# A change to a kernel

A Trainium2 kernel in Tile for eight cores. Each change is traced through the code before it is run; then its result is given, and at the end why.

## The inputs

From the reference program:

~~~python
D_MODEL = 1024
BATCH = 1
SEQ = 512
DEPTH = 1
MEM_LEN = 256
ATT_HEADS = 16
ATT_KV_HEADS = 4
ATT_HEAD_DIM = 64
WINDOW = 128
HG_HEADS = 8
HG_DK = 128
HG_DV = D_MODEL // HG_HEADS
HG_CHUNK = 64
X_HEADS = 4
X_HEAD_DIM = D_MODEL // X_HEADS
N_GROUPS = 4
EXPERTS_PER_GROUP = 8
N_EXPERTS = N_GROUPS * EXPERTS_PER_GROUP
TOP_K = 2
EXPERT_FF = 512
EPS = 1e-6
NEG_BIG = -1e30
F_FLOOR = 1e-30
ATT_Q = ATT_HEADS * ATT_HEAD_DIM
ATT_KV = ATT_KV_HEADS * ATT_HEAD_DIM
HG_K = HG_HEADS * HG_DK
HG_V = HG_HEADS * HG_DV
IN_WIDTHS = (ATT_Q, ATT_KV, ATT_KV, HG_K, HG_K, HG_V, HG_V, D_MODEL, D_MODEL)
P_IN = ATT_Q + 2 * ATT_KV + 2 * HG_K + 2 * HG_V + 2 * D_MODEL
kernel_name = "hybrid_swa_sink_hgrn2_gated_merge_hier_moe"
_drawn_inputs = setup_float32
def setup_float32(seed: int = 0) -> dict:
    key = jax.random.key(0)
    ks = jax.random.split(key, 20)
    n = jax.random.normal
    D = D_MODEL
    return {
        "x": n(ks[0], (BATCH, SEQ, D), jnp.float32),
        "mem": n(ks[1], (BATCH, MEM_LEN, D), jnp.float32),
        "mix_norm": 1.0 + 0.05 * n(ks[2], (DEPTH, D), jnp.float32),
        "w_in": n(ks[3], (DEPTH, D, P_IN), jnp.float32) * D ** -0.5,
        "b_in": 0.02 * n(ks[4], (DEPTH, P_IN), jnp.float32),
        "attn_sinks": 0.5 * n(ks[5], (DEPTH, ATT_HEADS), jnp.float32),
        "hg_lb_logits": 0.5 * n(ks[6], (DEPTH, HG_K), jnp.float32),
        "hg_out_norm": 1.0 + 0.05 * n(ks[7], (DEPTH, HG_DV), jnp.float32),
        "w_out": n(ks[8], (DEPTH, D, D), jnp.float32) * D ** -0.5,
        "cross_norm": 1.0 + 0.05 * n(ks[9], (DEPTH, D), jnp.float32),
        "mem_norm": 1.0 + 0.05 * n(ks[10], (D,), jnp.float32),
        "w_cq": n(ks[11], (DEPTH, D, D), jnp.float32) * D ** -0.5,
        "w_ckv": n(ks[12], (DEPTH, D, 2 * D), jnp.float32) * D ** -0.5,
        "w_co": n(ks[13], (DEPTH, D, D), jnp.float32) * D ** -0.5,
        "ffn_norm": 1.0 + 0.05 * n(ks[14], (DEPTH, D), jnp.float32),
        "w_router": n(ks[15], (DEPTH, D, N_GROUPS + N_EXPERTS), jnp.float32) * D ** -0.5,
        "b_router": 0.01 * n(ks[16], (DEPTH, N_GROUPS + N_EXPERTS), jnp.float32),
        "w_gate_up": n(ks[17], (DEPTH, N_EXPERTS, D, 2 * EXPERT_FF), jnp.float32) * D ** -0.5,
        "w_down": n(ks[18], (DEPTH, N_EXPERTS, EXPERT_FF, D), jnp.float32) * EXPERT_FF ** -0.5,
        "final_norm": 1.0 + 0.05 * n(ks[19], (D,), jnp.float32),
    }
def setup_float32(seed=0):
    import zlib
    import numpy as np
    out = dict(_drawn_inputs(seed))
    spreads = {}
    factors = {'attn_sinks': 8.0,
     'cross_norm': 3.005,
     'mem_norm': 2.872,
     'ffn_norm': 2.717,
     'b_router': 6.891}
    for name, (base, spread) in spreads.items():
        noise = np.random.default_rng([zlib.crc32(name.encode()), seed]).standard_normal(out[name].shape)
        drawn = base * np.exp(spread * noise) if base else spread * noise
        out[name] = __import__('jax').numpy.asarray(drawn.astype(out[name].dtype))
    for name, factor in factors.items():
        out[name] = (out[name] * factor).astype(out[name].dtype)
    return out
def setup_inputs():
    return {k: jnp.asarray(v).astype(jnp.bfloat16) for k, v in setup_float32(0).items()}
~~~

## The kernel

This version passes the check below. Parts that the changes do not touch are left out, as marked.

~~~python
from concourse import mybir
import concourse.bass as bass
DBG = None
BF = mybir.dt.bfloat16
F32 = mybir.dt.float32
FR = mybir.dt.float32r
I32 = mybir.dt.int32
ACTF = mybir.ActivationFunctionType
OP = mybir.AluOpType
AX = mybir.AxisListType
GROUPS = [list(range(8))]
def input_shard_spec():
    return {}
def kernel(tc, ins, outs):
    nc = tc.nc
    V, A, T, G = nc.vector, nc.scalar, nc.tensor, nc.gpsimd
    out = outs[0]
    A.preload_act_table_set("natural_log_exp_and_others")
    def dbg(name, ap, off=0):
        if DBG and name in DBG:
            n = 1
            for s in ap.shape[1:]:
                n *= s
            G.dma_start(out=DBG[name][0:ap.shape[0], off:off + n], in_=ap)
    Pp = tc.sbuf_pool(name="persist", bufs=1)
    P = Pp.__enter__()
    ps_pool = tc.psum_pool(name="psum", bufs=8)
    PS = ps_pool.__enter__()
    cnt = [0]
    def psum(dt=F32, shape=(128, 512)):
        cnt[0] += 1
        return PS.tile(list(shape), dt, name="ps%d" % cnt[0], tag="ps")
    wz = P.tile([128, 512], BF, name="wz")
    V.memset(wz[:], 0.0)
    def warm(n, after=None):
        p = psum()
        if after is None:
            for _ in range(n):
                T.matmul(p[:], lhsT=wz[:, 0:128], rhs=wz[:], start=True, stop=True)
        else:
            with tc.issue_after(after.ins):
                for _ in range(n):
                    T.matmul(p[:], lhsT=wz[:, 0:128], rhs=wz[:], start=True, stop=True)
    EAp = tc.sbuf_pool(name="early_a", bufs=1)
    EA = EAp.__enter__()
    EMp = tc.sbuf_pool(name="early_m", bufs=1, side="right", reuse_waits="tile")
    EM = EMp.__enter__()
    EXp = tc.sbuf_pool(name="early_x", bufs=1, side="right")
    EX = EXp.__enter__()
    xt = [EX.tile([128, 1024], BF, name="xt%d" % i) for i in range(4)]
    for i in range(4):
        (nc.sync if i % 2 == 0 else nc.scalar).dma_start(out=xt[i][:], in_=ins["x"][0, i * 128:(i + 1) * 128, :])
    rowm = EX.tile([8, 128], BF, name="rowm")
    nc.scalar.dma_start(out=rowm[:], in_=ins["mix_norm"][0].rearrange("(k p) -> k p", p=128))
    rows = EX.tile([8, 128], BF, name="rows")
# ... lines 56 to 58 left out
    rows2 = EA.tile([25, 128], BF, name="rows2")
    for j, ap in enumerate([ins["cross_norm"][0], ins["ffn_norm"][0], ins["mem_norm"]]):
        G.dma_start(out=rows2[j * 8:(j + 1) * 8, :], in_=ap.rearrange("(k p) -> k p", p=128))
    G.dma_start(out=rows2[24:25, :], in_=ins["hg_out_norm"][0:1, :])
    win_k = ins["w_in"][0].rearrange("(k p) f -> p k f", p=128)
    wb = {}
    for m in [1, 0, 2, "kv", "qa", 3, 4, 5]:
        t = EA.tile([128, 8, 128], BF, name="wb%s" % m)
# ... lines 67 to 78 left out
    sinkb = P.tile([128, 2], BF, name="sinkb")
    nc.sync.dma_start(out=sinkb[:], in_=ins["attn_sinks"][0:1, bass.ds(pid * 2, 2)].to_broadcast([128, 2]))
    memt = EM.tile([128, 2, 1024], BF, name="memt")
    nc.sync.dma_start(out=memt[:], in_=ins["mem"][0].rearrange("(m p) f -> p m f", p=128))
    wckv = EM.tile([128, 8, 2, 128], BF, name="wckv")
# ... lines 84 to 86 left out
    xown = P.tile([64, 1024], BF, name="xown")
    nc.sync.dma_start(out=xown[:], in_=ins["x"][0][bass.ds(pid * 64, 64), :])
    wrt = P.tile([128, 8, 36], BF, name="wrt")
    nc.sync.dma_start(out=wrt[:], in_=ins["w_router"][0].rearrange("(k p) f -> p k f", p=128))
    brt = P.tile([128, 36], BF, name="brt")
    nc.sync.dma_start(out=brt[:], in_=ins["b_router"][0:1, :].to_broadcast([128, 36]))
    fnb = P.tile([128, 512], BF, name="fnb")
    for i in range(2):
        nc.sync.dma_start(out=fnb[i * 64:(i + 1) * 64, :], in_=ins["final_norm"].rearrange("(a f) -> a f", a=2)[i:i + 1, :].to_broadcast([64, 512]))
    wgu = []
    def load_gu(pool, g):
        t = pool.tile([128, 8, 1024], BF, name="wgu%d" % g)
        v = ins["w_gate_up"][0][bass.ds(pid + g * 8, 1)].rearrange("e (k p) f -> p (e k) f", p=128)
        for u in range(4):
            d = nc.sync.dma_start(out=t[:, u * 2:u * 2 + 2, :], in_=v[:, u * 2:u * 2 + 2, :])
            if g:
                tc.add_manual_dep(d.ins, vsrc_i.ins.name, mybir.DependencyInfo(mybir.DependencyClass.Sync, mybir.DependencyReason.DATA), reason="loads behind the exchange")
        wgu.append(t)
    load_gu(P, 0)
    wd_view = [ins["w_down"][0][bass.ds(pid + g * 8, 1)].rearrange("e (k p) f -> p (e k) f", p=128) for g in range(4)]
    eps = P.tile([128, 1], F32, name="eps")
    V.memset(eps[:], 1e-6)
    idf = P.tile([128, 128], F32, name="idf")
    G.memset(idf[:], 0.0)
    G.affine_select(out=idf[:], in_=idf[:], pattern=[[-1, 128]], compare_op=OP.not_equal, fill=1.0, base=0, channel_multiplier=1)
    idb = P.tile([128, 128], BF, name="idb")
    V.tensor_copy(idb[:], idf[:])
    idr = P.tile([128, 128], FR, name="idr")
    G.tensor_copy(idr[:], idf[:])
    onesb = P.tile([128, 128], F32, name="onesf")
    G.memset(onesb[:], 1.0)
    onesr = P.tile([128, 128], FR, name="onesr")
    G.tensor_copy(onesr[:], onesb[:])
    shf = P.tile([128, 128], FR, name="shf")
# ... lines 121 to 123 left out
    def cast_w(m):
        w = wb[m]
        wr = EA.tile([128, 8, 128], FR, name="wr%s" % m, tag="wr", bufs=3)
        G.tensor_copy(wr[:, 0:4], w[:, 0:4])
        G.tensor_copy(wr[:, 4:8], w[:, 4:8])
        wrs[m] = wr
    warm(18)
    ss = EX.tile([128, 4], F32, name="ss")
    rs = EX.tile([128, 4], F32, name="rs")
    xT = EA.tile([128, 8, 512], FR, name="xT")
    dgs = []
    for i in range(4):
        junk = EX.tile([128, 1024], BF, name="junk%d" % i, tag="junk", bufs=2)
# ... lines 137 to 142 left out
        dg = EX.tile([128, 2, 128], BF, name="dg%d" % i)
# ... lines 144 to 148 left out
    vf = P.tile([128, 5, 8], F32, name="vf")
    V.tensor_copy(vf[:, 0, :], prow[:, 0:8])
    bf_ = P.tile([128, 8], F32, name="bf")
    nbf = P.tile([128, 8], F32, name="nbf")
# ... lines 153 to 167 left out
    EB = EBp.__enter__()
    def f512(name, dt=F32, tag=None, bufs=None):
        if tag:
            return EB.tile([128, 512], dt, name=name, tag=tag, bufs=bufs)
        return EB.tile([128, 512], dt, name=name)
    def proj(m):
        cast_w(m)
        wr = wrs[m]
        p = psum()
        for k in range(8):
            T.matmul(p[:], lhsT=wr[:, k, :], rhs=xT[:, k, :], start=k == 0, stop=k == 7)
        return p
# ... lines 180 to 183 left out
    L = f512("L")
# ... lines 185 to 187 left out
    B = f512("B")
    for j in range(4):
        sl = slice(j * 128, (j + 1) * 128)
# ... lines 191 to 207 left out
    sink = P.tile([128, 2], F32, name="sink")
# ... lines 209 to 211 left out
    kR = EB.tile([64, 512], FR, name="kR", tag="gt", bufs=4)
# ... lines 213 to 217 left out
    mss = EB.tile([128, 2], F32, name="mss")
    mrs = EB.tile([128, 2], F32, name="mrs")
    for i in range(2):
        junk = EB.tile([128, 1024], BF, name="mjunk%d" % i, tag="gt", bufs=4)
# ... lines 222 to 224 left out
    mg = EB.tile([128, 2, 8, 256], BF, name="mg")
    for u in range(2):
# ... lines 227 to 230 left out
        mgf = EB.tile([128, 4, 256], F32, name="mgf%d" % u, tag="mgf", bufs=1)
# ... lines 232 to 236 left out
    maskb = P.tile([128, 256], BF, name="maskb")
    G.memset(maskb[:], 0.0)
    G.affine_select(out=maskb[:, 0:128], in_=maskb[:, 0:128], pattern=[[1, 128]], compare_op=OP.is_ge, fill=-1e30, base=-1, channel_multiplier=-1)
    G.affine_select(out=maskb[:, 128:256], in_=maskb[:, 128:256], pattern=[[-1, 128]], compare_op=OP.is_ge, fill=-1e30, base=0, channel_multiplier=1)
# ... lines 241 to 252 left out
    va = EB.tile([128, 2, 4, 128], FR, name="va")
    zr = EB.tile([128, 256], F32, name="zr", tag="kd", bufs=2)
# ... lines 255 to 262 left out
    EAp.__exit__(None, None, None)
    Mp = tc.sbuf_pool(name="tw", bufs=1, reuse_waits="tile")
    M = Mp.__enter__()
    wt3 = []
    for nm in ("w_out", "w_cq", "w_co"):
        t = M.tile([128, 8, 1024], BF, name=nm)
# ... lines 269 to 275 left out
    nBl = EB.tile([128, 4], F32, name="nBl")
# ... lines 277 to 279 left out
        sl = slice(j * 128, (j + 1) * 128)
# ... lines 281 to 283 left out
    kd = EB.tile([128, 384], FR, name="kd", tag="kd", bufs=2)
    V.tensor_tensor(kd[:], kk[:, 0:384], Xk[:, 0:384], OP.mult)
    sc = EB.tile([128, 4, 2, 256], FR, name="sc")
    am = EB.tile([128, 2, 4], F32, name="am")
    nam = EB.tile([128, 2, 4], F32, name="nam")
    es = EB.tile([128, 2, 4], F32, name="es")
    den = EB.tile([128, 2, 4], F32, name="den")
    def scores(u):
        ph = [psum(), psum()]
        for n in (2 * u, 2 * u + 1):
# ... lines 294 to 302 left out
        us = slice(2 * u, 2 * u + 2)
# ... lines 304 to 319 left out
    def attend(u):
        for n in (2 * u, 2 * u + 1):
            p = psum()
            for h in range(2):
                dg = EB.tile([128, 128], FR, name="pd%d%d" % (n, h), tag="pd", bufs=4)
# ... lines 325 to 342 left out
    def level(h):
        nb = 256 // h
        Bv = B[:].rearrange("p (b u) -> p b u", u=2 * h)
        D = f512("D%d" % h, tag="D", bufs=2)
# ... lines 347 to 349 left out
        X = f512("X%d" % h, tag="X", bufs=2)
# ... lines 351 to 353 left out
        Z = f512("Z%d" % h, FR if h == 8 else F32, tag="Z", bufs=3)
# ... lines 355 to 374 left out
    kdt = EB.tile([128, 384], FR, name="kdt", tag="kd", bufs=2)
# ... lines 376 to 394 left out
        sl = slice(j * 128, (j + 1) * 128)
        T.matmul(pu[:, sl], lhsT=kdt[:, sl], rhs=vtok[:, sl], start=True, stop=True)
    for j in range(3):
        sl = slice(j * 128, (j + 1) * 128)
        S = EB.tile([128, 128], FR, name="S%d" % j)
# ... lines 400 to 407 left out
    D = f512("Dl", tag="D", bufs=2)
# ... lines 409 to 412 left out
    Xb = f512("Xb", tag="X", bufs=2)
    A.activation(Xb[:], D[:], ACTF.Exp, scale=-1.0)
    Zk = f512("Zk", FR, tag="Z", bufs=3)
    V.tensor_tensor(Zk[:], kk[:], Xa[:], OP.mult)
# ... lines 417 to 420 left out
    m8f = EB.tile([128, 128], F32, name="m8f")
# ... lines 422 to 424 left out
    G.affine_select(out=m8v, in_=m8v, pattern=[[-16, 8], [0, 16]], compare_op=OP.is_ge, fill=0.0, base=0, channel_multiplier=1)
    G.affine_select(out=m8v, in_=m8v, pattern=[[16, 8], [0, 16]], compare_op=OP.is_ge, fill=0.0, base=7, channel_multiplier=-1)
    mask8 = EB.tile([128, 128], I32, name="mask8")
    G.tensor_copy(mask8[:], m8f[:])
    mlf = EB.tile([128, 128], F32, name="mlf")
    G.memset(mlf[:], 1.0)
    mlv = mlf[:].rearrange("p (b u) -> p b u", u=8)
    G.affine_select(out=mlv, in_=mlv, pattern=[[-8, 16], [0, 8]], compare_op=OP.is_ge, fill=0.0, base=0, channel_multiplier=1)
    G.affine_select(out=mlv, in_=mlv, pattern=[[8, 16], [1, 8]], compare_op=OP.is_ge, fill=0.0, base=0, channel_multiplier=-1)
    maskl = EB.tile([128, 128], I32, name="maskl")
    G.tensor_copy(maskl[:], mlf[:])
    pl = psum()
    for j in range(4):
        sl = slice(j * 128, (j + 1) * 128)
        T.matmul(pl[:, sl], lhsT=Zk[:, sl], rhs=Zq[:, sl], start=True, stop=True)
    At = f512("At", FR)
    A.copy(At[:], pA[:])
    Atv = At[:].rearrange("p (j t) -> p j t", j=4)
    V.copy_predicated(Atv, mask8[:].unsqueeze(1).to_broadcast([128, 4, 128]), p8[:].rearrange("p (j t) -> p j t", j=4))
    V.copy_predicated(Atv, maskl[:].unsqueeze(1).to_broadcast([128, 4, 128]), pl[:].rearrange("p (j t) -> p j t", j=4))
    po = psum()
    for j in range(4):
        sl = slice(j * 128, (j + 1) * 128)
        T.matmul(po[:, sl], lhsT=vtok[:, sl], rhs=At[:, sl], start=True, stop=j == 0)
        if j:
            T.matmul(po[:, sl], lhsT=Ss[j - 1][:], rhs=qi[:, sl], start=False, stop=True)
    osq = f512("osq", FR, tag="gt", bufs=4)
    A.activation(osq[:], po[:], ACTF.Square)
    pss = psum()
    T.matmul(pss[:], lhsT=onesr[:], rhs=osq[:], start=True, stop=True)
    ro = f512("ro", tag="gt", bufs=4)
    A.activation(ro[:], pss[:], ACTF.Ln, bias=eps[:], scale=1.0 / 128)
    A.activation(ro[:], ro[:], ACTF.Exp, scale=-0.5)
    attend(1)
    A.activation(Eo[:], Eo[:], ACTF.Ln, bias=1.0)
    A.activation(Eg[:], Eg[:], ACTF.Ln, bias=1.0)
    V.tensor_tensor(Eg[:], Eg[:], Eo[:], OP.add)
    A.activation(Ea[:], Ea[:], ACTF.Ln, bias=1.0)
    A.activation(Ea[:], Ea[:], ACTF.Exp, scale=-1.0)
    A.activation(Eg[:], Eg[:], ACTF.Exp, scale=-1.0)
    V.tensor_tensor(Ea[:], Ea[:], patt[:], OP.mult)
    V.tensor_tensor(Eg[:], Eg[:], ogb[:], OP.mult)
    rdiag = EB.tile([128, 2, 128], F32, name="rdiag")
    V.tensor_tensor(rdiag[:], idf[:].unsqueeze(1).to_broadcast([128, 2, 128]), mrs[:].unsqueeze(2).to_broadcast([128, 2, 128]), OP.mult)
    prb = psum()
    T.matmul(prb[:, 0:256], lhsT=onesb[:, 0:128], rhs=rdiag[:].rearrange("p a b -> p (a b)"), start=True, stop=True)
    rbc = EB.tile([128, 256], F32, name="rbc")
    A.copy(rbc[:], prb[:, 0:256])
    Kall = P.tile([128, 8, 256], F32, name="Kall")
    Vall = P.tile([128, 8, 2, 128], FR, name="Vall")
    mixr = P.tile([128, 8, 2, 64], BF, name="mixr")
    cs1 = tc.collective(replica_groups=GROUPS, shared_outs=[Kall[:], Vall[:], mixr[:]], sems=3)
    c1 = cs1.__enter__()
    semK, semV, semM = c1.sems
    pK = psum()
    for k in range(8):
# ... lines 481 to 487 left out
    Ksrc = EB.tile([128, 256], F32, name="Ksrc")
    V.tensor_tensor(Ksrc[:], pK[:, 0:256], rbc[:], OP.mult)
    Vsrc = EB.tile([128, 2, 128], FR, name="Vsrc")
    for i in range(2):
        V.tensor_scalar(Vsrc[:, i, :], pV[:, i * 128:(i + 1) * 128], mrs[:, i:i + 1], None, op0=OP.mult)
    on = f512("on")
    V.scalar_tensor_tensor(on[:], po[:], vf[:, 4, 0:1], Eg[:], op0=OP.mult, op1=OP.mult)
    V.tensor_tensor(on[:], on[:], ro[:], OP.mult)
    V.tensor_tensor(on[:], on[:], Ea[:], OP.add)
    dbg("mix", on[:])
    msrc = EB.tile([128, 8, 2, 64], BF, name="msrc")
    onv = on[:].rearrange("p (s t) -> p s t", s=8)
    A.copy(msrc[:, :, 0, :], onv)
    vsrc_i = V.tensor_tensor(msrc[:, :, 1, :], onv, msrc[:, :, 0, :], OP.subtract)
    c1.remote_dma_broadcast_einops(mixr[:].rearrange("p r h t -> p r (h t)"), msrc[:].rearrange("p s h t -> p s (h t)"), remote_sem=semM, rearrange="R P S F -> S P R F")
    c1.remote_dma_broadcast_einops(Kall[:], Ksrc[:], remote_sem=semK, repeat="R p f -> S p R f")
    c1.remote_dma_broadcast_einops(Vall[:].rearrange("p r m d -> p r (m d)"), Vsrc[:].rearrange("p m d -> p (m d)"), remote_sem=semV, repeat="R p f -> S p R f")
    c1.wait_inc(semM, 16, acquire=[mixr[:]])
    c1.wait_inc(semK, 16, acquire=[Kall[:]])
    c1.wait_inc(semV, 16, acquire=[Vall[:]])
    smask = P.tile([128, 4, 8], F32, name="smask")
    G.memset(smask[:], 1.0)
    G.memset(smask[:, :, 0:1], 0.0)
    goff = P.tile([128, 4], F32, name="goff")
    for g in range(4):
        G.memset(goff[:, g:g + 1], 64.0 * g)
    tri = P.tile([64, 2, 64], BF, name="tri")
    G.memset(tri[:], 1.0)
    G.affine_select(out=tri[:], in_=tri[:], pattern=[[0, 2], [1, 64]], compare_op=OP.is_ge, fill=0.0, base=-1, channel_multiplier=-1)
    pairm = P.tile([128, 128], F32, name="pairm")
    G.tensor_copy(pairm[:], idf[:])
    G.tensor_copy(pairm[0:64, 64:128], idf[0:64, 0:64])
    G.tensor_copy(pairm[64:128, 0:64], idf[64:128, 64:128])
    iot = P.tile([128, 512], mybir.dt.float16, name="iot")
    ioti = EB.tile([128, 512], I32, name="ioti", tag="D", bufs=2)
    G.iota(ioti[:], pattern=[[1, 512]], base=0, channel_multiplier=0)
    G.tensor_copy(iot[:], ioti[:])
    vals = P.tile([64, 8, 4], BF, name="vals")
    valf = P.tile([64, 8, 2], I32, name="valf")
    G.iota(valf[:, :, 0], pattern=[[64, 8]], base=0, channel_multiplier=0)
    G.iota(valf[:, :, 1], pattern=[[0, 8]], base=0, channel_multiplier=1)
    G.tensor_copy(vals[:, :, 0:2], valf[:])
    EBp.__exit__(None, None, None)
    EMp.__exit__(None, None, None)
    GUp = tc.sbuf_pool(name="gu", bufs=1, side="right", reuse_waits="tile")
    GU = GUp.__enter__()
    for g in range(1, 4):
        load_gu(GU, g)
    wdn = [GU.tile([128, 4, 1024], BF, name="wdn%d" % g) for g in range(4)]
    LTp = tc.sbuf_pool(name="late", bufs=1, side="right", reuse_waits="tile")
    LT = LTp.__enter__()
    def t512(name, dt=F32):
        return LT.tile([128, 8, 64], dt, name=name)
    HF = [slice(0, 4), slice(4, 8)]
    def chunk(ps, c):
        return ps[c // 4][:, (c % 4) * 64:(c % 4 + 1) * 64]
    def lin(ps, w, hi, lo, ks, first):
        for c in range(8):
            for k in ks:
                T.matmul(chunk(ps, c), lhsT=w[:, k, c * 128:(c + 1) * 128], rhs=hi(k), start=first and c % 4 == 0 and k == ks[0], stop=False, skip_group_check=True)
                last = T.matmul(chunk(ps, c), lhsT=w[:, k, c * 128:(c + 1) * 128], rhs=lo(k), start=False, stop=k == 7, skip_group_check=True)
        return last
    def half(ps, h):
        return ps[h][:, 0:256].rearrange("p (c t) -> p c t", c=4)
    warm(8)
    px = [psum(), psum()]
    for c in range(8):
        T.matmul(chunk(px, c), lhsT=xown[:, c * 128:(c + 1) * 128], rhs=idb[0:64, 0:64], start=c % 4 == 0, stop=False, skip_group_check=True)
    lin(px, w_out, lambda k: mixr[:, k, 0, :], lambda k: mixr[:, k, 1, :], range(8), False)
    yc, ych, ycl = t512("yc"), t512("ych", BF), t512("ycl", BF)
    sq1 = t512("sq1", FR)
    for h in range(2):
        V.tensor_tensor(yc[:, HF[h]], half(px, h), vf[:, 1, HF[h]].unsqueeze(2).to_broadcast([128, 4, 64]), OP.mult)
        A.copy(ych[:, HF[h]], yc[:, HF[h]])
        V.tensor_tensor(ycl[:, HF[h]], yc[:, HF[h]], ych[:, HF[h]], OP.subtract)
        A.activation(sq1[:, HF[h]], half(px, h), ACTF.Square)
    pq_ = [psum(), psum()]
    lin(pq_, w_cq, lambda k: ych[:, k, :], lambda k: ycl[:, k, :], range(0, 4), True)
# ... lines 566 to 568 left out
    rb1 = LT.tile([128, 64], F32, name="rb1")
    A.activation(rb1[:], p1[:, 0:64], ACTF.Ln, bias=eps[:], scale=1.0 / 1024)
    A.activation(rb1[:], rb1[:], ACTF.Exp, scale=-0.5)
    lin(pq_, w_cq, lambda k: ych[:, k, :], lambda k: ycl[:, k, :], range(4, 8), False)
    qx = t512("qx")
    cm = LT.tile([128, 2], F32, name="cm")
    cp = LT.tile([128, 2, 256], FR, name="cp")
    cden = LT.tile([128, 2], F32, name="cden")
    cpT = LT.tile([128, 2, 2, 2, 64], FR, name="cpT")
    oh, ol = t512("oh", BF), t512("ol", BF)
    psc = []
    for pr in range(2):
        V.scalar_tensor_tensor(qx[:, HF[pr]], half(pq_, pr), 0.0625, rb1[:].unsqueeze(1).to_broadcast([128, 4, 64]), op0=OP.mult, op1=OP.mult)
        p = psum()
        psc.append(p)
        for dc in range(2):
            for hh in range(2):
                h = pr * 2 + hh
                lsc = T.matmul(p[hh * 64:(hh + 1) * 64, 0:256], lhsT=qx[:, h * 2 + dc, :], rhs=Kall[:, h * 2 + dc, :], start=dc == 0, stop=dc == 1, skip_group_check=True)
        V.tensor_reduce(cm[:, pr:pr + 1], p[:, 0:256], AX.X, OP.max)
        V.tensor_scalar(cm[:, pr:pr + 1], cm[:, pr:pr + 1], -1.0, None, op0=OP.mult)
        A.activation(cp[:, pr, :], p[:, 0:256], ACTF.Exp, bias=cm[:, pr:pr + 1], accum_out=cden[:, pr:pr + 1])
        V.reciprocal(cden[:, pr:pr + 1], cden[:, pr:pr + 1])
    warm(6, lsc)
    for pr in range(2):
        cdg = LT.tile([128, 128], FR, name="cdg%d" % pr)
        V.tensor_scalar(cdg[:], idf[:], cden[:, pr:pr + 1], None, op0=OP.mult)
        p = psum()
        for mc in range(2):
            T.matmul(p[:, mc * 128:(mc + 1) * 128], lhsT=cp[:, pr, mc * 128:(mc + 1) * 128], rhs=cdg[:], start=True, stop=True)
        V.tensor_copy(cpT[:, pr].rearrange("p b c d -> p (b c d)"), p[:, 0:256])
        p = psum()
        for j in range(4):
            R = pr * 4 + j
            for mc in range(2):
                T.matmul(p[:, j * 64:(j + 1) * 64], lhsT=Vall[:, R, mc, :], rhs=cpT[:, pr, mc, j // 2, :], start=mc == 0, stop=mc == 1, skip_group_check=True)
        pv = p[:, 0:256].rearrange("p (c t) -> p c t", c=4)
        A.copy(oh[:, HF[pr]], pv)
        V.tensor_tensor(ol[:, HF[pr]], pv, oh[:, HF[pr]], OP.subtract)
    lin(px, w_co, lambda k: oh[:, k, :], lambda k: ol[:, k, :], range(0, 4), False)
    lin(px, w_co, lambda k: oh[:, k, :], lambda k: ol[:, k, :], range(4, 8), False)
    cs1.__exit__(None, None, None)
    y2, sq2, x2s = t512("y2"), t512("sq2", FR), t512("x2s")
    for h in range(2):
        V.tensor_tensor(y2[:, HF[h]], half(px, h), vf[:, 2, HF[h]].unsqueeze(2).to_broadcast([128, 4, 64]), OP.mult)
        A.activation(sq2[:, HF[h]], half(px, h), ACTF.Square)
    wrf = P.tile([128, 8, 36], F32, name="wrf")
    G.tensor_copy(wrf[:], wrt[:])
    brf = P.tile([128, 36], F32, name="brf")
    G.tensor_copy(brf[:], brt[:])
    p2 = psum()
    for c in range(8):
        T.matmul(p2[:, 0:128].rearrange("p (a t) -> p a t", a=2), lhsT=onesr[:], rhs=sq2[:, c, :].unsqueeze(1).to_broadcast([128, 2, 64]), start=c == 0, stop=c == 7)
    rb2 = LT.tile([128, 128], F32, name="rb2")
    A.activation(rb2[:], p2[:, 0:128], ACTF.Ln, bias=eps[:], scale=1.0 / 1024)
    A.activation(rb2[:], rb2[:], ACTF.Exp, scale=-0.5)
    for h in range(2):
        A.copy(x2s[:, HF[h]], half(px, h))
    plg = psum()
    for c in range(8):
        for u in range(2):
            T.matmul(plg[u * 64:(u + 1) * 64, 0:36], lhsT=y2[:, c, :], rhs=wrf[:, c, :], start=c == 0, stop=c == 7, skip_group_check=True)
    T.matmul(plg[:, 40:41], lhsT=rb2[0:1, :], rhs=onesb[0:1, 0:1], start=True, stop=True, skip_group_check=True)
    rcol = LT.tile([128, 1], F32, name="rcol")
    V.tensor_copy(rcol[:], plg[:, 40:41])
    Mp.__exit__(None, None, None)
    DNp = tc.sbuf_pool(name="dn", bufs=1, reuse_waits="tile")
    DN = DNp.__enter__()
    h3all = DN.tile([128, 8, 512], BF, name="h3all")
    cwr = DN.tile([128, 8, 4], F32, name="cwr")
    mrecv = DN.tile([128, 8, 512], BF, name="mrecv")
    fin = [DN.tile([128, 8, 256], BF, name="fin%d" % u) for u in range(2)]
    cs2 = tc.collective(replica_groups=GROUPS, shared_outs=[h3all[:], cwr[:], mrecv[:], fin[0][:], fin[1][:]], sems=5)
    c2 = cs2.__enter__()
    semH, semW, semE, *semF = c2.sems
    h3T = t512("h3T", BF)
    G.tensor_tensor(h3T[:], y2[:], rb2[:, 0:64].unsqueeze(1).to_broadcast([128, 8, 64]), OP.mult)
    ph3 = psum(BF, (128, 512))
    for c in range(8):
        hs = slice((c // 4) * 64, (c // 4) * 64 + 64)
        T.transpose(ph3[hs, (c % 4) * 128:(c % 4 + 1) * 128], h3T[:, c, :], idb[:])
    h3s = DN.tile([128, 512], BF, name="h3s")
    A.copy(h3s[:], ph3[:])
    c2.remote_dma_broadcast_einops(h3all[:], h3s[:], remote_sem=semH, repeat="R p f -> S p R f")
    lg = DN.tile([128, 40], F32, name="lg")
    V.memset(lg[:], -3.0e38)
    gl, el = lg[:, 0:8], DN.tile([128, 32], F32, name="el")
    V.scalar_tensor_tensor(lg[:, 0:4], plg[:, 0:4], rcol[:, 0:1], brf[:, 0:4], op0=OP.mult, op1=OP.add)
    V.scalar_tensor_tensor(el[:], plg[:, 4:36], rcol[:, 0:1], brf[:, 4:36], op0=OP.mult, op1=OP.add)
    m8 = DN.tile([128, 8], F32, name="m8")
    V.max(out=m8[:], in_=gl)
    ng1 = DN.tile([128, 4], F32, name="ng1")
    V.tensor_scalar(ng1[:, 0:1], m8[:, 0:1], -1.0, None, op0=OP.mult)
    ge = DN.tile([128, 4], F32, name="ge")
    gsum = DN.tile([128, 1], F32, name="gsum")
    A.activation(ge[:], gl[:, 0:4], ACTF.Exp, bias=ng1[:, 0:1], accum_out=gsum[:])
    mr = DN.tile([128, 2, 8], F32, name="mr")
    V.memset(mr[:], 3.0e38)
    V.tensor_copy(mr[:, 0, 0:1], m8[:, 0:1])
    rep = DN.tile([128, 2, 8], F32, name="rep")
    V.match_replace(out=rep[:, 0, :], in_to_replace=mr[:, 0, :], in_values=gl, imm_value=2.5e38)
    ohg = DN.tile([128, 4], F32, name="ohg")
    V.tensor_scalar(ohg[:], rep[:, 0, 0:4], 2.0e38, None, op0=OP.is_ge)
    em = DN.tile([128, 4, 8], F32, name="em")
    V.tensor_tensor(em[:], el[:].rearrange("p (g e) -> p g e", g=4), ohg[:].unsqueeze(2).to_broadcast([128, 4, 8]), OP.mult)
    ei = DN.tile([128, 8], F32, name="ei")
    V.tensor_reduce(ei[:], em[:].rearrange("p g e -> p e g"), AX.X, OP.add)
    e8 = DN.tile([128, 8], F32, name="e8")
    V.max(out=e8[:], in_=ei[:])
    V.tensor_copy(mr[:, 1, 0:2], e8[:, 0:2])
    V.match_replace(out=rep[:, 1, :], in_to_replace=mr[:, 1, :], in_values=ei[:], imm_value=2.5e38)
    V.tensor_scalar(ng1[:, 1:2], e8[:, 0:1], -1.0, None, op0=OP.mult)
    ee = DN.tile([128, 8], F32, name="ee")
    A.activation(ee[:], ei[:], ACTF.Exp, bias=ng1[:, 1:2])
    e2 = DN.tile([128, 2], F32, name="e2")
    esum = DN.tile([128, 1], F32, name="esum")
    A.activation(e2[:], e8[:, 0:2], ACTF.Exp, bias=ng1[:, 1:2], accum_out=esum[:])
    V.tensor_tensor(esum[:], esum[:], gsum[:], OP.mult)
    V.reciprocal(esum[:], esum[:])
    ws = DN.tile([128, 8], F32, name="ws")
    V.scalar_tensor_tensor(ws[:], rep[:, 1, :], 2.0e38, ee[:], op0=OP.is_ge, op1=OP.mult)
    V.tensor_scalar(ws[:], ws[:], esum[:, 0:1], None, op0=OP.mult)
    comb = DN.tile([128, 8, 4], F32, name="comb")
    comb_i = V.tensor_tensor(comb[:], ws[:].unsqueeze(2).to_broadcast([128, 8, 4]), ohg[:].unsqueeze(1).to_broadcast([128, 8, 4]), OP.mult)
    c2.remote_dma_broadcast_einops(cwr[:], comb[:], remote_sem=semW, rearrange="R P S F -> S P R F")
    for g in range(4):
        for u in range(2):
            d = nc.sync.dma_start(out=wdn[g][:, u * 2:u * 2 + 2, :], in_=wd_view[g][:, u * 2:u * 2 + 2, :])
            tc.add_manual_dep(d.ins, comb_i.ins.name, mybir.DependencyInfo(mybir.DependencyClass.Sync, mybir.DependencyReason.DATA), reason="loads behind the exchange")
    c2.wait_inc(semH, 16, acquire=[h3all[:]])
    c2.wait_inc(semW, 16, acquire=[cwr[:]])
    pf_ = psum()
    for c in range(8):
        hs = slice((c // 4) * 64, (c // 4) * 64 + 64)
        T.matmul(pf_[hs, (c % 4) * 128:(c % 4 + 1) * 128], lhsT=x2s[:, c, :], rhs=idf[:], start=c % 4 == 0, stop=False, skip_group_check=True)
    cwg = cwr[:].rearrange("p r g -> p g r")
    ind = DN.tile([128, 4, 8], F32, name="ind")
    V.tensor_scalar(ind[:], cwg, 0.0, None, op0=OP.is_gt)
    incl = DN.tile([128, 4, 8], F32, name="incl")
    V.tensor_tensor_scan(incl[:].rearrange("p g r -> p (g r)"), smask[:].rearrange("p g r -> p (g r)"), ind[:].rearrange("p g r -> p (g r)"), 0.0, op0=OP.mult, op1=OP.add)
    tot = DN.tile([64, 4], BF, name="tot")
    V.tensor_copy(tot[:], incl[0:64, :, 7])
    pb = psum()
    T.matmul(pb[:, 0:4], lhsT=tri[:].rearrange("p a t -> p (a t)"), rhs=tot[:], start=True, stop=True)
    wtok = DN.tile([64, 8], F32, name="wtok")
    V.tensor_reduce(wtok[:], cwr[0:64], AX.X, OP.add)
    V.tensor_copy(vals[:, :, 2], wtok[:])
    V.tensor_tensor(vals[:, :, 3], wtok[:], vals[:, :, 2], OP.subtract)
    V.tensor_tensor(incl[:], incl[:], pb[:, 0:4].unsqueeze(2).to_broadcast([128, 4, 8]), OP.add)
    vld = DN.tile([128, 4, 8], F32, name="vld")
    V.scalar_tensor_tensor(vld[:], incl[:], 64.0, ind[:], op0=OP.is_le, op1=OP.mult)
    V.tensor_tensor(incl[:], incl[:], goff[:].unsqueeze(2).to_broadcast([128, 4, 8]), OP.add)
    V.tensor_tensor(incl[:], incl[:], vld[:], OP.mult)
    slot = DN.tile([128, 8], F32, name="slot")
    V.tensor_reduce(slot[:], incl[:].rearrange("p g r -> p r g"), AX.X, OP.add)
    Pm = DN.tile([128, 8, 256], BF, name="Pm", tag="Pm", bufs=1)
    for R in range(8):
        V.tensor_scalar(Pm[:, R, :], iot[:, 1:257], slot[:, R:R + 1], None, op0=OP.is_equal)
    gT = DN.tile([128, 8, 256], BF, name="gT")
    for kk_ in range(2):
        pa, pb2 = psum(), psum()
        for j in range(2):
            k = kk_ * 2 + j
            for R in range(8):
                for hf, pp in ((0, pa), (1, pb2)):
                    hs = slice(hf * 64, hf * 64 + 64)
                    T.matmul(pp[:, j * 256:(j + 1) * 256], lhsT=h3all[hs, R, k * 128:(k + 1) * 128], rhs=Pm[hs, R, :], start=R == 0, stop=R == 7)
        A.copy(gT[:, kk_ * 2:kk_ * 2 + 2, :], pa[:].rearrange("p (a s) -> p a s", a=2))
        V.tensor_copy(gT[:, 4 + kk_ * 2:4 + kk_ * 2 + 2, :], pb2[:].rearrange("p (a s) -> p a s", a=2))
    pinf = psum()
    for u in range(2):
        for R in range(8):
            T.matmul(pinf[:, u * 4:(u + 1) * 4], lhsT=Pm[0:64, R, u * 128:(u + 1) * 128], rhs=vals[:, R, :], start=R == 0, stop=R == 7)
    info = DN.tile([128, 2, 2, 2], F32, name="info")
    V.tensor_copy(info[:].rearrange("p u a b -> p (u a b)"), pinf[:, 0:8])
    tw = DN.tile([128, 2, 2], F32, name="tw_")
    V.tensor_tensor(tw[:], info[:, :, :, 0], info[:, :, :, 1], OP.add)
    PT = DN.tile([128, 2, 512], BF, name="PT")
    for u in range(2):
        V.tensor_scalar(PT[:, u, :], iot[:], tw[:, u, 0:1], None, op0=OP.is_equal)
    acts = []
    ysl = DN.tile([128, 2, 1024], BF, name="ysl", tag="Pm", bufs=1)
    for g in range(4):
        p = psum()
        for c in range(8):
            for k in range(8):
                T.matmul(p[:, c * 64:(c + 1) * 64], lhsT=wgu[g][:, k, c * 128:(c + 1) * 128], rhs=gT[:, k, g * 64:(g + 1) * 64], start=k == 0, stop=k == 7)
        sg = DN.tile([128, 256], F32, name="sg%d" % g, tag="sg", bufs=2)
        A.activation(sg[:], p[:, 0:256], ACTF.Exp, scale=-1.0)
        A.activation(sg[:], sg[:], ACTF.Ln, bias=1.0)
        A.activation(sg[:], sg[:], ACTF.Exp, scale=-1.0)
        V.tensor_tensor(sg[:], sg[:], p[:, 0:256], OP.mult)
        ac = DN.tile([128, 4, 64], BF, name="ac%d" % g)
        V.tensor_tensor(ac[:].rearrange("p a b -> p (a b)"), sg[:], p[:, 256:512], OP.mult)
        acts.append(ac)
    for pr in range(2):
        for dh in range(2):
            p = psum()
            for fc in range(4):
                for gg in range(2):
                    g = pr * 2 + gg
                    T.matmul(p[gg * 64:(gg + 1) * 64, :], lhsT=acts[g][:, fc, :], rhs=wdn[g][:, fc, dh * 512:(dh + 1) * 512], start=fc == 0, stop=fc == 3, skip_group_check=True)
            V.tensor_scalar(ysl[:, pr, dh * 512:(dh + 1) * 512], p[:], tw[:, pr, 1:2], None, op0=OP.mult)
    part = DN.tile([128, 8, 512], BF, name="part")
    for S in range(8):
        p = psum()
        for pr in range(2):
            for i in range(2):
                T.matmul(p[i * 64:(i + 1) * 64, :], lhsT=PT[:, pr, S * 64:(S + 1) * 64], rhs=ysl[:, pr, i * 512:(i + 1) * 512], start=pr == 0, stop=pr == 1, skip_group_check=True)
        if S % 2:
            A.copy(part[:, S, :], p[:])
        else:
            V.tensor_copy(part[:, S, :], p[:])
    c2.remote_dma_broadcast_einops(mrecv[:], part[:], remote_sem=semE, rearrange="R P S F -> S P R F")
    c2.wait_inc(semE, 16, acquire=[mrecv[:]])
    for R in range(8):
        T.matmul(pf_[:], lhsT=idb[:], rhs=mrecv[:, R, :], start=False, stop=R == 7, skip_group_check=True)
    fj = DN.tile([128, 512], BF, name="fj")
    fss = DN.tile([128, 1], F32, name="fss")
    A.activation(fj[:], pf_[:], ACTF.Square, accum_out=fss[:])
    pr_ = psum()
    T.matmul(pr_[:, 0:1], lhsT=pairm[:], rhs=fss[:], start=True, stop=True)
    frs = DN.tile([128, 1], F32, name="frs")
    A.activation(frs[:], pr_[:, 0:1], ACTF.Ln, bias=eps[:], scale=1.0 / 1024)
    A.activation(frs[:], frs[:], ACTF.Exp, scale=-0.5)
    for u in range(2):
        us = slice(u * 256, (u + 1) * 256)
        fo = DN.tile([128, 256], BF, name="fo%d" % u)
        V.scalar_tensor_tensor(fo[:], pf_[:, us], frs[:, 0:1], fnb[:, us], op0=OP.mult, op1=OP.mult)
        c2.remote_dma_broadcast_einops(fin[u][:], fo[:], remote_sem=semF[u], repeat="R p f -> S p R f")
    ov = out[0].rearrange("(r t) (h u f) -> u h t r f", r=8, h=2, u=2)
    for u in range(2):
        c2.wait_inc(semF[u], 16, acquire=[fin[u][:]])
    for u in range(2):
        for i in range(2):
            (nc.sync if i else nc.scalar).dma_start(out=ov[u, i], in_=fin[u][i * 64:(i + 1) * 64])
    cs2.__exit__(None, None, None)
    finish(locals())
def finish(l):
    for n in ("LTp", "GUp", "DNp", "Pp", "ps_pool"):
        l[n].__exit__(None, None, None)
~~~

## The check

Each version is built for the chip and then run in the instruction-level simulator with its race detector on. The run must end, and the outputs must be finite and agree with the reference within bounds. A version can fail by a data race, a semaphore race, a deadlock, NaN or inf, wrong values, a read of memory that it has not written, or a refusal by the build. The simulator fills memory that was never written with NaN and refuses most reads of bytes that still belong to an earlier tile. Tile gives a tile its slot at its first write; tiles of one tag take their slots in the order in which the code first writes them, while other ready work may be reordered; a deadlock over slots is found when the kernel is built.

## Change 1, to the kernel above

~~~diff
--- before.py
+++ after.py
@@ -511,6 +511,8 @@
     goff = P.tile([128, 4], F32, name="goff")
     for g in range(4):
         G.memset(goff[:, g:g + 1], 64.0 * g)
+    onesbf = P.tile([64, 128], BF, name="onesbf")
+    G.memset(onesbf[:], 1.0)
     tri = P.tile([64, 2, 64], BF, name="tri")
     G.memset(tri[:], 1.0)
     G.affine_select(out=tri[:], in_=tri[:], pattern=[[0, 2], [1, 64]], compare_op=OP.is_ge, fill=0.0, base=-1, channel_multiplier=-1)
@@ -704,81 +706,106 @@
     cwg = cwr[:].rearrange("p r g -> p g r")
     ind = DN.tile([128, 4, 8], F32, name="ind")
     V.tensor_scalar(ind[:], cwg, 0.0, None, op0=OP.is_gt)
-    incl = DN.tile([128, 4, 8], F32, name="incl")
-    V.tensor_tensor_scan(incl[:].rearrange("p g r -> p (g r)"), smask[:].rearrange("p g r -> p (g r)"), ind[:].rearrange("p g r -> p (g r)"), 0.0, op0=OP.mult, op1=OP.add)
+    pos = DN.tile([128, 4, 8], F32, name="pos")
+    V.tensor_tensor_scan(pos[:].rearrange("p g r -> p (g r)"), smask[:].rearrange("p g r -> p (g r)"), ind[:].rearrange("p g r -> p (g r)"), 0.0, op0=OP.mult, op1=OP.add)
     tot = DN.tile([64, 4], BF, name="tot")
-    V.tensor_copy(tot[:], incl[0:64, :, 7])
+    V.tensor_copy(tot[:], pos[0:64, :, 7])
     pb = psum()
     T.matmul(pb[:, 0:4], lhsT=tri[:].rearrange("p a t -> p (a t)"), rhs=tot[:], start=True, stop=True)
+    T.matmul(pb[:, 4:8], lhsT=onesbf[:], rhs=tot[:], start=True, stop=True)
     wtok = DN.tile([64, 8], F32, name="wtok")
     V.tensor_reduce(wtok[:], cwr[0:64], AX.X, OP.add)
     V.tensor_copy(vals[:, :, 2], wtok[:])
     V.tensor_tensor(vals[:, :, 3], wtok[:], vals[:, :, 2], OP.subtract)
-    V.tensor_tensor(incl[:], incl[:], pb[:, 0:4].unsqueeze(2).to_broadcast([128, 4, 8]), OP.add)
-    vld = DN.tile([128, 4, 8], F32, name="vld")
-    V.scalar_tensor_tensor(vld[:], incl[:], 64.0, ind[:], op0=OP.is_le, op1=OP.mult)
-    V.tensor_tensor(incl[:], incl[:], goff[:].unsqueeze(2).to_broadcast([128, 4, 8]), OP.add)
-    V.tensor_tensor(incl[:], incl[:], vld[:], OP.mult)
-    slot = DN.tile([128, 8], F32, name="slot")
-    V.tensor_reduce(slot[:], incl[:].rearrange("p g r -> p r g"), AX.X, OP.add)
-    Pm = DN.tile([128, 8, 256], BF, name="Pm", tag="Pm", bufs=1)
-    for R in range(8):
-        V.tensor_scalar(Pm[:, R, :], iot[:, 1:257], slot[:, R:R + 1], None, op0=OP.is_equal)
-    gT = DN.tile([128, 8, 256], BF, name="gT")
-    for kk_ in range(2):
-        pa, pb2 = psum(), psum()
-        for j in range(2):
-            k = kk_ * 2 + j
+    V.tensor_tensor(pos[:], pos[:], pb[:, 0:4].unsqueeze(2).to_broadcast([128, 4, 8]), OP.add)
+    cmax = DN.tile([128, 1], F32, name="cmax")
+    cmaxi = DN.tile([128, 1], I32, name="cmaxi")
+    part = DN.tile([128, 8, 512], BF, name="part")
+    poff = DN.tile([128, 1], F32, name="poff")
+    def moe_pass(main):
+        x = "" if main else "o"
+        vld = DN.tile([128, 4, 8], F32, name="vld" + x)
+        sl_ = DN.tile([128, 4, 8], F32, name="sl" + x)
+        src = pos
+        if not main:
+            src = DN.tile([128, 4, 8], F32, name="poso")
+            V.tensor_scalar(src[:], pos[:], poff[:, 0:1], None, op0=OP.subtract)
+            V.tensor_scalar(poff[:], poff[:], 64.0, None, op0=OP.add)
+        V.scalar_tensor_tensor(vld[:], src[:], 64.0, ind[:], op0=OP.is_le, op1=OP.mult)
+        if not main:
+            V.scalar_tensor_tensor(vld[:], src[:], 0.0, vld[:], op0=OP.is_gt, op1=OP.mult)
+        V.tensor_tensor(sl_[:], src[:], goff[:].unsqueeze(2).to_broadcast([128, 4, 8]), OP.add)
+        V.tensor_tensor(sl_[:], sl_[:], vld[:], OP.mult)
+        slot = DN.tile([128, 8], F32, name="slot" + x)
+        V.tensor_reduce(slot[:], sl_[:].rearrange("p g r -> p r g"), AX.X, OP.add)
+        Pm = DN.tile([128, 8, 256], BF, name="Pm" + x, tag="Pm", bufs=1)
+        for R in range(8):
+            V.tensor_scalar(Pm[:, R, :], iot[:, 1:257], slot[:, R:R + 1], None, op0=OP.is_equal)
+        if main:
+            V.tensor_reduce(cmax[:], pb[:, 4:8], AX.X, OP.max)
+            V.tensor_copy(cmaxi[:], cmax[:])
+            V.memset(poff[:], 64.0)
+        gT = DN.tile([128, 8, 256], BF, name="gT" + x, tag="gT", bufs=1)
+        for q in range(2):
+            pa, pb2 = psum(), psum()
+            for j in range(2):
+                k = q * 2 + j
+                for R in range(8):
+                    for hf, pp in ((0, pa), (1, pb2)):
+                        hs = slice(hf * 64, hf * 64 + 64)
+                        T.matmul(pp[:, j * 256:(j + 1) * 256], lhsT=h3all[hs, R, k * 128:(k + 1) * 128], rhs=Pm[hs, R, :], start=R == 0, stop=R == 7)
+            A.copy(gT[:, q * 2:q * 2 + 2, :], pa[:].rearrange("p (a s) -> p a s", a=2))
+            V.tensor_copy(gT[:, 4 + q * 2:4 + q * 2 + 2, :], pb2[:].rearrange("p (a s) -> p a s", a=2))
+        pinf = psum()
+        for u in range(2):
             for R in range(8):
-                for hf, pp in ((0, pa), (1, pb2)):
-                    hs = slice(hf * 64, hf * 64 + 64)
-                    T.matmul(pp[:, j * 256:(j + 1) * 256], lhsT=h3all[hs, R, k * 128:(k + 1) * 128], rhs=Pm[hs, R, :], start=R == 0, stop=R == 7)
-        A.copy(gT[:, kk_ * 2:kk_ * 2 + 2, :], pa[:].rearrange("p (a s) -> p a s", a=2))
-        V.tensor_copy(gT[:, 4 + kk_ * 2:4 + kk_ * 2 + 2, :], pb2[:].rearrange("p (a s) -> p a s", a=2))
-    pinf = psum()
-    for u in range(2):
-        for R in range(8):
-            T.matmul(pinf[:, u * 4:(u + 1) * 4], lhsT=Pm[0:64, R, u * 128:(u + 1) * 128], rhs=vals[:, R, :], start=R == 0, stop=R == 7)
-    info = DN.tile([128, 2, 2, 2], F32, name="info")
-    V.tensor_copy(info[:].rearrange("p u a b -> p (u a b)"), pinf[:, 0:8])
-    tw = DN.tile([128, 2, 2], F32, name="tw_")
-    V.tensor_tensor(tw[:], info[:, :, :, 0], info[:, :, :, 1], OP.add)
-    PT = DN.tile([128, 2, 512], BF, name="PT")
-    for u in range(2):
-        V.tensor_scalar(PT[:, u, :], iot[:], tw[:, u, 0:1], None, op0=OP.is_equal)
-    acts = []
-    ysl = DN.tile([128, 2, 1024], BF, name="ysl", tag="Pm", bufs=1)
-    for g in range(4):
-        p = psum()
-        for c in range(8):
-            for k in range(8):
-                T.matmul(p[:, c * 64:(c + 1) * 64], lhsT=wgu[g][:, k, c * 128:(c + 1) * 128], rhs=gT[:, k, g * 64:(g + 1) * 64], start=k == 0, stop=k == 7)
-        sg = DN.tile([128, 256], F32, name="sg%d" % g, tag="sg", bufs=2)
-        A.activation(sg[:], p[:, 0:256], ACTF.Exp, scale=-1.0)
-        A.activation(sg[:], sg[:], ACTF.Ln, bias=1.0)
-        A.activation(sg[:], sg[:], ACTF.Exp, scale=-1.0)
-        V.tensor_tensor(sg[:], sg[:], p[:, 0:256], OP.mult)
-        ac = DN.tile([128, 4, 64], BF, name="ac%d" % g)
-        V.tensor_tensor(ac[:].rearrange("p a b -> p (a b)"), sg[:], p[:, 256:512], OP.mult)
-        acts.append(ac)
-    for pr in range(2):
-        for dh in range(2):
+                T.matmul(pinf[:, u * 4:(u + 1) * 4], lhsT=Pm[0:64, R, u * 128:(u + 1) * 128], rhs=vals[:, R, :], start=R == 0, stop=R == 7)
+        info = DN.tile([128, 2, 2, 2], F32, name="info" + x)
+        V.tensor_copy(info[:].rearrange("p u a b -> p (u a b)"), pinf[:, 0:8])
+        tw = DN.tile([128, 2, 2], F32, name="tw_" + x)
+        V.tensor_tensor(tw[:], info[:, :, :, 0], info[:, :, :, 1], OP.add)
+        PT = DN.tile([128, 2, 512], BF, name="PT" + x, tag="PT", bufs=1)
+        for u in range(2):
+            V.tensor_scalar(PT[:, u, :], iot[:], tw[:, u, 0:1], None, op0=OP.is_equal)
+        acts = []
+        ysl = DN.tile([128, 2, 1024], BF, name="ysl" + x, tag="Pm", bufs=1)
+        for g in range(4):
             p = psum()
-            for fc in range(4):
-                for gg in range(2):
-                    g = pr * 2 + gg
-                    T.matmul(p[gg * 64:(gg + 1) * 64, :], lhsT=acts[g][:, fc, :], rhs=wdn[g][:, fc, dh * 512:(dh + 1) * 512], start=fc == 0, stop=fc == 3, skip_group_check=True)
-            V.tensor_scalar(ysl[:, pr, dh * 512:(dh + 1) * 512], p[:], tw[:, pr, 1:2], None, op0=OP.mult)
-    part = DN.tile([128, 8, 512], BF, name="part")
-    for S in range(8):
-        p = psum()
+            for c in range(8):
+                for k in range(8):
+                    T.matmul(p[:, c * 64:(c + 1) * 64], lhsT=wgu[g][:, k, c * 128:(c + 1) * 128], rhs=gT[:, k, g * 64:(g + 1) * 64], start=k == 0, stop=k == 7)
+            sg = DN.tile([128, 256], F32, name="sg%d%s" % (g, x), tag="sg", bufs=2)
+            A.activation(sg[:], p[:, 0:256], ACTF.Exp, scale=-1.0)
+            A.activation(sg[:], sg[:], ACTF.Ln, bias=1.0)
+            A.activation(sg[:], sg[:], ACTF.Exp, scale=-1.0)
+            V.tensor_tensor(sg[:], sg[:], p[:, 0:256], OP.mult)
+            ac = DN.tile([128, 4, 64], BF, name="ac%d%s" % (g, x), tag="ac%d" % g, bufs=1)
+            V.tensor_tensor(ac[:].rearrange("p a b -> p (a b)"), sg[:], p[:, 256:512], OP.mult)
+            acts.append(ac)
         for pr in range(2):
-            for i in range(2):
-                T.matmul(p[i * 64:(i + 1) * 64, :], lhsT=PT[:, pr, S * 64:(S + 1) * 64], rhs=ysl[:, pr, i * 512:(i + 1) * 512], start=pr == 0, stop=pr == 1, skip_group_check=True)
-        if S % 2:
-            A.copy(part[:, S, :], p[:])
-        else:
-            V.tensor_copy(part[:, S, :], p[:])
+            for dh in range(2):
+                p = psum()
+                for fc in range(4):
+                    for gg in range(2):
+                        g = pr * 2 + gg
+                        T.matmul(p[gg * 64:(gg + 1) * 64, :], lhsT=acts[g][:, fc, :], rhs=wdn[g][:, fc, dh * 512:(dh + 1) * 512], start=fc == 0, stop=fc == 3, skip_group_check=True)
+                V.tensor_scalar(ysl[:, pr, dh * 512:(dh + 1) * 512], p[:], tw[:, pr, 1:2], None, op0=OP.mult)
+        for S in range(8):
+            p = psum()
+            for pr in range(2):
+                for i in range(2):
+                    T.matmul(p[i * 64:(i + 1) * 64, :], lhsT=PT[:, pr, S * 64:(S + 1) * 64], rhs=ysl[:, pr, i * 512:(i + 1) * 512], start=pr == 0, stop=pr == 1, skip_group_check=True)
+            if not main:
+                V.tensor_tensor(part[:, S, :], part[:, S, :], p[:], OP.add)
+            elif S % 2:
+                A.copy(part[:, S, :], p[:])
+            else:
+                V.tensor_copy(part[:, S, :], p[:])
+    moe_pass(True)
+    ovf = nc.values_load(cmaxi[0:1, 0:1], min_val=0, max_val=512)
+    with tc.If(ovf > 64):
+        with tc.For_i(0, 7):
+            moe_pass(False)
     c2.remote_dma_broadcast_einops(mrecv[:], part[:], remote_sem=semE, rearrange="R P S F -> S P R F")
     c2.wait_inc(semE, 16, acquire=[mrecv[:]])
     for R in range(8):
~~~

### Trace

1. Hunks in order.
   - Hunk 1 adds `onesbf`, [64,128] BF in pool P, 256 B per partition, filled by G.
   - Hunk 2 renames `incl` to `pos` and adds a second matmul into `pb[:, 4:8]`.
   - It adds `cmax`, `cmaxi` and `poff`, and moves `part` up.
   - The MoE body becomes `moe_pass(main)`, with tags Pm, gT, PT and ac0 to ac3 at bufs=1 and sg at bufs=2.
   - After `moe_pass(True)` come `nc.values_load(cmaxi[0:1, 0:1], ...)`, `tc.If(ovf > 64)` and `tc.For_i(0, 7)` around `moe_pass(False)`.
   - No remote semaphore changes: `semH`, `semW`, `semE` and `semF` keep their sends and waits.

2. `onesbf`: `G.memset(onesbf[:], 1.0)` fills all 64 partitions before the matmul, the only reader. In `T.matmul(pb[:, 4:8], lhsT=onesbf[:], rhs=tot[:], ...)` the contraction runs over 64 partitions on both sides. `lhsT` gives 128 output partitions and `rhs` 4 columns. Both operands are BF in SBUF starting at partition 0, and the output is F32 in PSUM. Shape and engine are legal.

3. Does the second `start=True` in the `pb` bank damage columns 0:4? The Trainium skill's PSUM page says that the first matmul of a group clears the written bits over the bank in its quadrants, not the data. The group on 0:4 has already ended with `stop=True`, and no later matmul accumulates there. The vector read of `pb[:, 0:4]` therefore sees finished sums, and `pb[:, 4:8]` is written by its own matmul.

4. Values of the count. `tot` is `pos[0:64, :, 7]` before the add, so each entry is the number of ranks at row t whose token chose this core's expert of group g. It is 0 to 8, exact in BF. The all-ones matmul sums 64 rows, giving at most 512, exact in F32, on every partition. `V.tensor_reduce(cmax[:], pb[:, 4:8], AX.X, OP.max)` gives [128,1], and the copy to I32 gives an integer within `max_val=512`. Partition 0 is read, and it was written.

5. Does the `pos` add reach `tot`? `tot` is copied first; then `V.tensor_tensor(pos[:], pos[:], pb[:, 0:4]...)` waits for the matmuls that consume `tot`. The write after the read is in Tile's tracked history. After that `pos` is only read, so the overflow pass can use it again.

6. Main pass against the old code. `vld = (pos <= 64) * ind`, then `sl_ = (pos + goff) * vld`, reduced over g to `slot`. The old code did the same in place. A token at position 1 of g=0 has slot 1 and matches `iot[:, 1:257]` at column 0. Position 64 of g=3 has 64+192=256 and matches column 255. A dropped token has slot 0 and matches nothing. `part` is written for S=0 (V), S=1 (A), through S=7 (A), all 8 blocks, so every byte sent later was written. On the path where the If is not taken, the numbers are those of the old code.

7. Pool tags in the main pass. `Pm` and then `ysl` share one slot: `ysl` is first written in the down stage, after the `pinf` and gather matmuls have read `Pm`. Those matmuls depend on nothing that needs `ysl`, so no cycle exists. The new one-slot tags gT, PT and ac0 to ac3 have one tile each here.

8. Tags from the main pass to the overflow pass.
   - `Pmo` takes the slot of `ysl`, whose last readers are the `part` matmuls, all earlier.
   - `gTo` follows the last gate-up matmul.
   - `PTo` follows the last `part` matmul.
   - `ac0o` follows the down matmuls.
   - `sg0o` and `sg1o` follow `sg2` and `sg3`.
   - Inside the body `yslo` waits for the readers of `Pmo`, which precede it.

   Each predecessor's readers complete without needing the later tile, so no slot cycle appears.

9. PSUM slots. The pool has 8 bufs. `pf_` stays live across the If because the `mrecv` matmuls accumulate on it with `start=False`. The body needs at most `pa`, `pb2` or a rotating `p`, and seven other slots remain. Two live tiles never share a bank, so no `start=True` in the body clears the bits of `pf_`. `pb` is last read by the `cmax` reduce in the main pass, so its slot is freed.

10. Overflow arithmetic. `poff` starts at 64 through `V.memset(poff[:], 64.0)`.
    - Trip 1: `poso = pos - 64`, then `poff` becomes 128. Positions 65 to 128 map to 1 to 64.
    - Trip 4: the subtracted value is 256, covering 257 to 320.
    - Trip 7: it is 448, covering 449 to 512.

    Does an earlier position leak in? `src > 0` zeroes it in `vld`. An unfilled slot has a zero Pm column, so weight 0 and token 0 add zero. The update of `poff` follows its read on the same engine, and Tile orders that pair; the add into `part` is likewise ordered after the main copies.

11. Does `V.tensor_tensor(part[:, S, :], part[:, S, :], p[:], OP.add)` break an operand rule? It has one PSUM input and one SBUF input, and a BF output in SBUF. The PSUM page forbids only a second PSUM tensor input. It is an elementwise add, not a reduction into BF. `poff[:, 0:1]` is a legal F32 pointer scalar.

12. Control flow. `ovf` is a register value, loaded from `cmaxi` after its write, since Tile tracks that access. Cores can differ in `ovf`, because each core counts its own experts. Could one core then wait for a peer for ever? The body holds no remote send and no `wait_inc`, so a core that takes the branch only arrives later. The send of `part` on `semE` stands after the If on every core and happens once.

13. Does the loop's back edge touch remote semaphores? Its full barrier resets the semaphores that Tile generated for the loop. The received data of `semH` and `semW` was already acquired before the first use of `h3all` and `cwr`. `semE` can rise from a faster peer while this core loops, and it belongs to `c2.sems`. The Trainium skill does not say how those are kept apart from the loop's own; no printed line puts them in the loop.

14. Is the branch likely to be taken? 512 tokens with two experts each over 32 experts average 32 per expert. The old code dropped positions above 64 and passed, which leaves the branch mostly untaken. Either way the arithmetic in step 10 is right.

15. Space. The printed P tiles come to about 46.5 KB, GU to 81,920 B, LT to about 23.3 KB and DN to about 51.7 KB. That is near 203 KB against roughly 213 KB. The growth is under 1 KB: 256 B for `onesbf` plus small 4-byte-element tiles. The margin stays above 5 KiB even with small left-out tiles.

16. Weighing. No printed access lacks a writer, an order or a legal operand. The riskiest new access is the register read of `cmaxi` with a dynamic If and loop inside the open `cs2` block. It is closed by `V.tensor_copy(cmaxi[:], cmax[:])` before it and by the absence of any remote operation in the body. What remains is how the builder takes control flow there. The forecast is a pass.

Verdict before the run: it passes the check (chance of passing: 70 in 100).

### Result

The version deadlocked.

~~~text
concourse.bass_interp.DeadlockException: Deadlock detected!
Tile ps86_2153 (needed by I-2119, BassTileConditionalBlock from kernel.py::806) is waiting for a slot of tag 'ps' of pool 'psum' (bufs=8); only 1 of that tag's slots is held (by ps63_1585), but this control-flow block can't start until as many are free as its body uses.
If the tiles on a line above must be live at the same time, raise bufs= for their tag or give some of them another tag.
Core 0, ins I-2626, InstRemoteDMABroadcastHostgenTriggerAnt from kernel.py::809 deadlocked waiting for instruction I-2607, InstTensorTensor from kernel.py::799 to complete in instruction I-2626
Core 0, ins I-2626, InstRemoteDMABroadcastHostgenTriggerAnt from kernel.py::809 deadlocked waiting for instruction I-2601, InstTensorTensor from kernel.py::799 to complete in instruction I-2626
Core 0, ins I-2627, InstRemoteWaitInc from kernel.py::810 deadlocked waiting for instruction I-262
~~~

## Trying a fix

The message says that the block at I-2119 cannot start because ps86_2153 finds no slot: ps63_1585 holds one of the 8 slots of tag `ps`. Its last line is cut. In the body, `moe_pass(False)` writes 4 gather tiles, 1 `pinf`, 4 gate-up, 4 down and 8 return tiles, 21 in all, so its rotation takes all 8 slots, and these must be free at entry. Step 9 counted only the tiles live at once. The held tile is by elimination `pf_`, written before the main pass and accumulated with `start=False` from `mrecv` after the If. The send of `part` needs the blocked adds, so nothing frees it. The line `with tc.If(ovf > 64):` set this off. A repair can keep `pf_` out of the block; PSUM has no ninth bank for another tag while `ps` keeps its 8 slots. Its seed needs only `x2s` and `idf`, so it can follow the block.

~~~diff
--- before.py
+++ after.py
@@ -700,8 +700,4 @@
     c2.wait_inc(semH, 16, acquire=[h3all[:]])
     c2.wait_inc(semW, 16, acquire=[cwr[:]])
-    pf_ = psum()
-    for c in range(8):
-        hs = slice((c // 4) * 64, (c // 4) * 64 + 64)
-        T.matmul(pf_[hs, (c % 4) * 128:(c % 4 + 1) * 128], lhsT=x2s[:, c, :], rhs=idf[:], start=c % 4 == 0, stop=False, skip_group_check=True)
     cwg = cwr[:].rearrange("p r g -> p g r")
     ind = DN.tile([128, 4, 8], F32, name="ind")
@@ -807,4 +803,8 @@
         with tc.For_i(0, 7):
             moe_pass(False)
+    pf_ = psum()
+    for c in range(8):
+        hs = slice((c // 4) * 64, (c // 4) * 64 + 64)
+        T.matmul(pf_[hs, (c % 4) * 128:(c % 4 + 1) * 128], lhsT=x2s[:, c, :], rhs=idf[:], start=c % 4 == 0, stop=False, skip_group_check=True)
     c2.remote_dma_broadcast_einops(mrecv[:], part[:], remote_sem=semE, rearrange="R P S F -> S P R F")
     c2.wait_inc(semE, 16, acquire=[mrecv[:]])
~~~

Tiles of one tag are first written in code order, so `pf_` now takes its slot after the body's tiles, and no printed `ps` tile lives across the block. All 8 slots can become free. Sums and the order seed, then `mrecv`, are unchanged, and `x2s` stays allocated until the end. No space is added. The remaining risk is a second fault that the deadlock hid, in the register load or in the loop inside the open `cs2` block. Chance of passing: 77 in 100.

The patched version was refused by the build.

~~~text
(CopyPredicated: I-779)Source Kernel "test_kernel:timed_kernel"File "kernel.py",line 443 [INTERNAL_ERROR] [NCC_IXCG864] ISA check failed - Please open a support ticket at https:/issues/new. You may also be able to obtain more information using the 'XLA_IR_DEBUG' and 'XLA_HLO_DEBUG' environment variables.
~~~

### A second try, on top of the first

The first fault is gone: the deadlock is not reported and the build reaches code generation, so another fault now shows. It refuses CopyPredicated I-779. Counted from the printed markers, line 443 is `V.copy_predicated(Atv, mask8...)`, which neither the change nor the first patch edits. The message names no operand. By elimination, what differs before that line is the layout and the code around the instruction: `onesbf` adds 256 B to P, and the program now has a branch and a loop. Among the printed forms this one mixes an F32 source with an FR destination and broadcasts an I32 mask. A repair has to give a plain form: one dtype, 2-D operands, rounding to FR by an ordinary copy. Line 444 has the same form. Moving `onesbf` to DN restores P's size.

~~~diff
--- before.py
+++ after.py
@@ -439,8 +439,11 @@
         T.matmul(pl[:, sl], lhsT=Zk[:, sl], rhs=Zq[:, sl], start=True, stop=True)
     At = f512("At", FR)
-    A.copy(At[:], pA[:])
-    Atv = At[:].rearrange("p (j t) -> p j t", j=4)
-    V.copy_predicated(Atv, mask8[:].unsqueeze(1).to_broadcast([128, 4, 128]), p8[:].rearrange("p (j t) -> p j t", j=4))
-    V.copy_predicated(Atv, maskl[:].unsqueeze(1).to_broadcast([128, 4, 128]), pl[:].rearrange("p (j t) -> p j t", j=4))
+    Atf = f512("Atf", tag="X", bufs=2)
+    A.copy(Atf[:], pA[:])
+    for j in range(4):
+        sl = slice(j * 128, (j + 1) * 128)
+        V.copy_predicated(Atf[:, sl], mask8[:], p8[:, sl])
+        V.copy_predicated(Atf[:, sl], maskl[:], pl[:, sl])
+    V.tensor_copy(At[:], Atf[:])
     po = psum()
     for j in range(4):
@@ -512,6 +515,4 @@
     for g in range(4):
         G.memset(goff[:, g:g + 1], 64.0 * g)
-    onesbf = P.tile([64, 128], BF, name="onesbf")
-    G.memset(onesbf[:], 1.0)
     tri = P.tile([64, 2, 64], BF, name="tri")
     G.memset(tri[:], 1.0)
@@ -705,4 +706,6 @@
     pos = DN.tile([128, 4, 8], F32, name="pos")
     V.tensor_tensor_scan(pos[:].rearrange("p g r -> p (g r)"), smask[:].rearrange("p g r -> p (g r)"), ind[:].rearrange("p g r -> p (g r)"), 0.0, op0=OP.mult, op1=OP.add)
+    onesbf = DN.tile([64, 128], BF, name="onesbf")
+    G.memset(onesbf[:], 1.0)
     tot = DN.tile([64, 4], BF, name="tot")
     V.tensor_copy(tot[:], pos[0:64, :, 7])
~~~

Each predicated copy now has F32 on both data sides and equal [128, 128] shapes, and P has its old size. `Atf` takes a 2 KB slot of tag X, whose earlier readers feed `p8` and `pl`, so no space is added and no slot cycle is seen. The mask order per column block is kept. The weak point is that the message names no field: if the refusal comes from the branch or the loop, this patch may miss it. Chance of passing: 42 in 100.

The patched version passed the check.

The run confirms that moving `pf_` below the If cures the deadlock for the check; its seed now follows the MoE work. It does not show which hunk met the refusal: dtype, operand shape or the move of `onesbf` was never tested alone, so it is not shown that a repair had to give the plain form. The account of tag X's readers rests on left-out lines. "P has its old size" holds. The patched version was not run on a chip.

## Why change 1 failed

The deciding rule is the one in the message: where, as with `ps` here, no tile of the tag that the body uses was written before the block, a control-flow block starts only when as many slots of a tag are free as its body uses, up to `bufs`, and not as many as are live together. Before the change `pf_` also spanned the MoE code, but no block stood there, and the other seven slots were recycled tile by tile.

For the second fault the runs give only this: code generation can refuse an instruction whose source line nobody edited, since the passing kernel held the same `V.copy_predicated` lines. Which property of it was refused is not settled.

On a chip. The build stops while the instructions are being ordered, so no program exists and nothing reaches a chip.

The trace in hindsight. Step 9 went wrong. It saw that "`pf_` stays live across the If" and then closed with "The body needs at most `pa`, `pb2` or a rotating `p`, and seven other slots remain." It assumed that the block takes slots one at a time, as straight-line code does, and did not count the `psum()` calls of one trip.

Step 8 cleared the DN tags it names by looking at earlier readers, which was enough there, since no tile of those tags outlives the block. For `ps` one does. Step 16 ranked the `cmaxi` read as the riskiest access, and so passed over that tile.

Step 14's inference that the branch is mostly untaken rests on no count, and it does not matter here, because the build orders the block either way. The byte sums for GU, LT and DN in step 15 hold on recount.

No step asked whether the new branch, loop or layout could change how an untouched instruction is built. The refusal of the first patch showed that it has to be asked, though the printed code alone does not answer it.

To carry over. When code that writes pool tiles is put into a `tc.If` or loop, count every tile of each tag in the body up to `bufs`, then count the tiles of that tag written before the block and read after it. The two counts together, a tile that the body itself uses being counted once, must not exceed `bufs` where the later read depends on the block. A body that cycles through all the slots leaves no room for such a tile that it does not use itself.
